# A change to a kernel

A Trainium2 kernel in Tile for eight cores. Each change is traced through the code before it is run; then its result is given, and at the end why.

## The inputs

From the reference program:

~~~python
D_MODEL = 1024
BATCH = 1
SEQ = 512
DEPTH = 1
EPS = 1e-5
SSD_EXPAND = 2
D_SSD = SSD_EXPAND * D_MODEL
SSD_HEAD_DIM = 64
SSD_HEADS = D_SSD // SSD_HEAD_DIM
SSD_GROUPS = 4
SSD_STATE = 128
SSD_CONV = 4
SSD_CHUNK = 128
D_CONV_IN = D_SSD + 2 * SSD_GROUPS * SSD_STATE
POOL_WINDOWS = (2, 4, 8, 16)
N_POOL_GROUPS = len(POOL_WINDOWS)
D_POOL = D_MODEL
POOL_GROUP_DIM = D_POOL // N_POOL_GROUPS
N_BRANCHES = 2
IN_SPLITS = (D_SSD, D_CONV_IN, SSD_HEADS, D_POOL, N_BRANCHES * D_MODEL)
D_IN_PROJ = sum(IN_SPLITS)
N_EXPERTS = 32
TOP_K = 4
D_EXPERT = D_MODEL
SWIGLU_LIMIT = 7.0
SWIGLU_ALPHA = 1.702
MOE_BLOCK = 128
kernel_name = 'hybrid_ssd_pool_moe_adaln_block'
_first_inputs = setup_float32
~~~

The reference program's inputs, by name, type and shape, before any split over the cores:

~~~text
x: bfloat16 [1, 512, 1024]
c: bfloat16 [1, 1024]
w_ada: bfloat16 [1, 1024, 6144]
b_ada: bfloat16 [1, 6144]
norm_mix_w: bfloat16 [1, 1024]
w_in: bfloat16 [1, 1024, 8224]
conv_w: bfloat16 [1, 4, 3072]
conv_b: bfloat16 [1, 3072]
dt_bias: bfloat16 [1, 32]
a_log: bfloat16 [1, 32]
d_skip: bfloat16 [1, 32]
ssd_norm_w: bfloat16 [1, 2048]
w_ssd_out: bfloat16 [1, 2048, 1024]
w_pool: bfloat16 [1, 4, 256, 256]
pool_scale: bfloat16 [1, 1024]
w_pool_out: bfloat16 [1, 1024, 1024]
w_out: bfloat16 [1, 1024, 1024]
norm_ffn_w: bfloat16 [1, 1024]
w_router: bfloat16 [1, 1024, 32]
b_router: bfloat16 [1, 32]
w_gu: bfloat16 [1, 32, 1024, 2048]
b_gu: bfloat16 [1, 32, 2048]
w_down: bfloat16 [1, 32, 1024, 1024]
b_down: bfloat16 [1, 32, 1024]
norm_final_w: bfloat16 [1024]
~~~

## The kernel

This version passes the check below. Parts that the changes do not touch are left out, as marked.

~~~python
import ml_dtypes
import numpy as np
from concourse import bass, mybir
BF = mybir.dt.bfloat16
F32 = mybir.dt.float32
I32 = mybir.dt.int32
AF = mybir.ActivationFunctionType
OP = mybir.AluOpType
GROUPS = [list(range(8))]
EPS = 1e-5
ET = mybir.EngineType
W8 = ("core_a", "core_b", "hbm")
W4 = ("core_a", "core_b")
Z0, XS0, B0, C0, DT0, U0, G0 = 0, 2048, 4096, 4608, 5120, 5152, 6176
def input_shard_spec():
    return {
        "w_ada": (None, None, W8),
        "b_ada": (None, W8),
        "dt_bias": (None, W8),
        "a_log": (None, W8),
        "d_skip": (None, W8),
        "ssd_norm_w": (None, W8),
# ... lines 23 to 31 left out
def pool_table():
    tab = np.zeros((4, 128, 3, 128), np.float32)
    for g, w in enumerate((2, 4, 8, 16)):
        full = np.zeros((256, 256), np.float32)
        for t in range(256):
            lo = max(0, t - w + 1)
            full[t, lo : t + 1] = 1.0 / min(t + 1, w)
            full[t, t] -= 1.0
        tab[g, :, 0, :] = full[:128, :128].T
        tab[g, :, 1, :] = full[128:, 128:].T
        tab[g, :, 2, :] = full[128:, :128].T
    return tab.reshape(512, 384).astype(ml_dtypes.bfloat16)
def bc(ap, axis, n):
    ap = ap.unsqueeze(axis)
    shape = list(ap.shape)
    shape[axis] = n
    return ap.broadcast_to(shape)
def kernel(tc, ins, outs):
    nc = tc.nc
    out = outs[0]
    V = nc.vector
    S = nc.scalar
    P = nc.gpsimd
    T = nc.tensor
# ... lines 56 to 83 left out
    ):
        def ps(shape, dt=F32):
            return psp.tile(shape, dt, name="ps", tag="ps")
        def mm(o, l, r, start=True, stop=True):
            return T.matmul(o, l, r, start=start, stop=stop)
        nrs = [0]
        def rsqrt(t, alloc=None):
            shape = list(t.shape)
            nrs[0] += 1
            alloc = alloc or (lambda n: per.tile(shape, F32, name=n))
# ... lines 94 to 102 left out
        hm = per.tile([128, 1], F32, name="hm")
        P.memset(hm[:], -0.5)
        def rsq(t):
            n, m = t.shape
            P.tensor_tensor(t[:], t[:], hm[0:n, 0:1].broadcast_to([n, m]), OP.pow)
        wu = []
        def load(i, n, t=None, on=None):
            t = t or ring.tile([128, 8, 1024], BF, name="wu")
# ... lines 111 to 127 left out
        def after(inst, on):
            tc.add_manual_dep(
                inst.ins,
                on.ins.name,
                mybir.DependencyInfo(mybir.DependencyClass.Sync, mybir.DependencyReason.DATA),
                reason="keep the queue short for an exchange",
            )
        def rows(ap):
            return ap.rearrange("(k p) -> k p", p=128)
        cc_ = per.tile([128, 8], BF, name="cc_")
        with nc.allow_non_contiguous_dma(reason="one column per 128 values"):
            S.dma_start(out=cc_[:], in_=ins["c"][0].rearrange("(k p) -> p k", p=128))
        CB = per.tile([128, 640], BF, name="CB")
        CF = per.tile([128, 541], F32, name="CF")
        S.dma_start(out=CB[:], in_=cb_d[:, :])
        U1f, ONf, IDf, IOf = (CF[:, i * 128 : (i + 1) * 128] for i in range(4))
        IDb, ONb, USb, NEGb, IOb = (CB[:, i * 128 : (i + 1) * 128] for i in range(5))
        vr = per.tile([64, 128], BF, name="vr")
        def row8(r, ap):
            P.dma_start(out=vr[r : r + ap.shape[0], :], in_=ap)
        with tc.sbuf_pool(name="mix", bufs=1) as mx:
            off = [0]
            def at(shape, dt, name, o=None):
                n = int(np.prod(shape[1:])) * mybir.dt.size(dt)
                n = (n + 31) // 32 * 32
                if o is None:
                    o = off[0]
                    off[0] += n
                return mx.tile(shape, dt, name=name, offset=o)
# ... lines 157 to 173 left out
            DI = at([128, 4, 128], BF, "DI")
# ... lines 175 to 179 left out
            def tnt(name, i, dt=BF):
                return at([128, 512], dt, f"{name}{i}", t0o + 2048 * i)
# ... lines 182 to 197 left out
            cw = per.tile([4, 512], BF, name="cw")
            cbrow = per.tile([1, 512], BF, name="cbrow")
# ... lines 200 to 205 left out
            sm = per.tile([128, 12], BF, name="sm")
            for i, k in enumerate(("dt_bias", "a_log", "d_skip")):
                P.dma_start(out=sm[:, 4 * i : 4 * i + 4], in_=ins[k][0].partition_broadcast(128))
            WX, WB, WC, WD, WU, WZ, WG = 0, 256, 384, 512, 516, 644, 900
# ... lines 210 to 213 left out
            with tc.manual_schedule(engines={ET.DVE, ET.PE}):
                ch = per.tile([128, 8], F32, name="ch")
                th = per.tile([128, 8], F32, name="th")
                cact = per.tile([128, 8], BF, name="cact")
                S.activation(th[:], cc_[:], AF.Tanh, scale=0.5)
                V.tensor_scalar(ch[:], cc_[:], 0.5, None, op0=OP.mult)
                V.scalar_tensor_tensor(cact[:], th[:], 1.0, ch[:], op0=OP.add, op1=OP.mult)
                ssx = per.tile([128, 4], F32, name="ssx")
                rx = per.tile([128, 4], F32, name="rx")
                for t in range(4):
                    if t % 2:
                        V.scalar_tensor_tensor(tmpx[1][:], xt[:, t, :], 1.0, xt[:, t, :], op0=OP.mult, op1=OP.mult, accum_out=ssx[:, t : t + 1])
                    else:
                        S.activation(tmpx[0][:], xt[:, t, :], AF.Square, accum_out=ssx[:, t : t + 1])
                V.tensor_scalar(rx[:], ssx[:], 1.0 / 1024, EPS, op0=OP.mult, op1=OP.add)
                rsqrt(rx)
                for t in range(4):
                    if t:
                        V.tensor_scalar(xt[:, t, :], xt[:, t, :], rx[:, t : t + 1], None, op0=OP.mult)
                    else:
                        S.activation(xt[:, t, :], xt[:, t, :], AF.Copy, scale=rx[:, t : t + 1])
                vc = per.tile([128, 34], F32, name="vc")
                pm = [ps([128, 6]) for _ in range(2)]
                pxs = []
                def matvec(hf):
                    for i in range(6):
                        for k in range(4 * hf, 4 * hf + 4):
                            mm(pm[hf][:, i : i + 1], wada[:, k, i * 128 : (i + 1) * 128], cact[:, k : k + 1], k % 4 == 0, k % 4 == 3)
                def xpose(d):
                    px = ps([128, 2, 512], BF)
                    pxs.append(px)
                    for dd in range(2):
                        for t in range(4):
                            T.transpose(px[:, dd, t * 128 : (t + 1) * 128], xt[:, t, (d + dd) * 128 : (d + dd + 1) * 128], IDb)
                matvec(0)
                xpose(0)
                xpose(2)
                matvec(1)
                pv = ps([128, 34], BF)
                T.transpose(pv[:], vr[0:34, :], IDb[0:34, 0:34])
                V.tensor_copy(vc[:], pv[:])
                xpose(4)
                xpose(6)
                modo = per.tile([128, 6], F32, name="modo")
                V.tensor_tensor(modo[:], pm[0][:], vc[:, 24:30], OP.add)
                modi = V.tensor_tensor(modo[:], pm[1][:], modo[:], OP.add)
            mod = per.tile([128, 8, 6], F32, name="mod")
            with tc.collective(replica_groups=GROUPS, shared_outs=[mod[:]], sems=1) as cc:
                inc = cc.remote_dma_broadcast_einops(mod[:], modo[:], remote_sem=cc.sems[0], repeat="R p f -> S p R f")
                cc.wait_inc(cc.sems[0], inc, acquire=[mod[:]])
            ld = nc.sync.dma_start(out=wi[:, :, WB : WB + 128], in_=win[:, :, bass.ds(g_sp * 128 + B0, 128)])
            after(ld, modi)
# ... lines 266 to 268 left out
            wr = per.tile([128, 8, 32], BF, name="wr")
            nc.sync.dma_start(out=wr[:], in_=ins["w_router"][0].rearrange("(k p) n -> p k n", p=128))
            brb = per.tile([64, 32], BF, name="brb")
# ... lines 272 to 278 left out
            bgr = per.tile([96, 128], BF, name="bgr")
            nc.sync.dma_start(out=bgr[0:64, :], in_=ins["b_gu"][0].rearrange("e (f p) -> (e f) p", p=128))
            nc.sync.dma_start(out=bgr[64:96, :], in_=ins["b_down"][0].rearrange("e (f p) -> (e f) p", p=128))
            wo = ring.tile([128, 8, 1024], BF, name="wu")
# ... lines 283 to 288 left out
            aTh = per.tile([96, 128], BF, name="aTh")
            P.memset(aTh[:], 0.0)
            P.memset(up[:, :, 0:3], 0.0)
            onr = per.tile([1, 512], BF, name="onr")
            P.memset(onr[:], 1.0)
            cbh = per.tile([1, 512], BF, name="cbh")
            P.tensor_scalar(cbh[:], cbrow[:], 0.5, None, op0=OP.mult)
            dtb = per.tile([128, 4], F32, name="dtb")
            Ab = per.tile([128, 4], F32, name="Ab")
            Df = per.tile([128, 4], F32, name="Df")
# ... lines 299 to 302 left out
            for j in range(4):
                T.transpose(pcw[:, 4 * j : 4 * j + 4], cw[:, j * 128 : (j + 1) * 128], IDb[0:4, 0:4])
            cwc = per.tile([128, 16], F32, name="cwc")
            V.tensor_scalar(cwc[:], pcw[:], 0.5, None, op0=OP.mult)
            P.tensor_tensor(dg[:, 8:16], bc(IDb, 1, 8), bc(cwc[:, 8:16], 2, 128), OP.mult)
            P.tensor_tensor(dg[:, 0:8], bc(IDb, 1, 8), bc(cwc[:, 0:8], 2, 128), OP.mult)
            P.tensor_tensor(DI[:], bc(IDb, 1, 4), bc(Df[:], 2, 128), OP.mult)
            mv = mod[:].rearrange("p a b -> p (a b)")
            shm, scm, gam, shf, scf, gaf = (mv[:, i * 8 : (i + 1) * 8] for i in range(6))
            am = per.tile([128, 8], F32, name="am")
            af = per.tile([128, 8], F32, name="af")
            gah = per.tile([128, 8], F32, name="gah")
            V.scalar_tensor_tensor(am[:], scm, 1.0, vc[:, 0:8], op0=OP.add, op1=OP.mult)
            for k in range(8):
                px = pxs[k // 2][:, k % 2, :]
                if k in (1, 3, 6):
                    S.activation(hT[:, k, :], px, AF.Identity, bias=shm[:, k : k + 1], scale=am[:, k : k + 1])
                else:
                    V.tensor_scalar(hT[:, k, :], px, am[:, k : k + 1], shm[:, k : k + 1], op0=OP.mult, op1=OP.add)
            def proj(p, col, k0=0):
                for k in range(8):
                    mm(p, wi[:, k, col : col + 128], hT[:, k, :], k == 0, k == 7)
            def proj_up(j):
                pu = ps([128, 512])
                proj(pu[:], j * 128)
                if j % 2:
                    S.copy(up[:, j, 3:515], pu[:])
                else:
                    V.tensor_copy(up[:, j, 3:515], pu[:])
            BC = at([128, 2, 512], BF, "BC", base + 4096)
            eo = [base + 6144]
            def ate(shape, dt, name):
                n = int(np.prod(shape[1:])) * mybir.dt.size(dt)
                eo[0] += n
                assert eo[0] <= end - 1024
                return at(shape, dt, name, eo[0] - n)
            def conv_bc(j):
                pb = ps([128, 512])
                for k in range(4):
                    mm(pb[:], dg[:, 4 * j + k, :], up[:, j, k : k + 512], k == 0, False)
                mm(pb[:], cbh[:, j * 128 : (j + 1) * 128], onr[:], False, True)
                tn = tnt("tnh", j - 2)
                S.activation(tn[:], pb[:], AF.Tanh)
                V.scalar_tensor_tensor(BC[:, j - 2, :], tn[:], 1.0, pb[:], op0=OP.add, op1=OP.mult)
            ut = at([128, 4, 128], BF, "ut", end - 1024)
            dtr = per.tile([128, 4, 4], F32, name="dtr")
# ... lines 349 to 356 left out
            dta = per.tile([128, 4, 4], F32, name="dta")
            dt = per.tile([128, 4, 4], F32, name="dt")
            aa = per.tile([128, 4, 4], F32, name="aa")
            V.scalar_tensor_tensor(dta[:], dtr[:], -1.0, dtr[:], op0=OP.mult, op1=OP.max)
            S.activation(dta[:], dta[:], AF.Exp, scale=-1.0)
            S.activation(dta[:], dta[:], AF.Ln, bias=1.0)
            V.scalar_tensor_tensor(dt[:], dtr[:], 0.0, dta[:], op0=OP.max, op1=OP.add)
# ... lines 364 to 373 left out
            nac = per.tile([128, 16], F32, name="nac")
            dte = per.tile([128, 16], F32, name="dte")
            cde = per.tile([128, 16], F32, name="cde")
# ... lines 377 to 380 left out
            rem = per.tile([16, 128], F32, name="rem")
# ... lines 382 to 393 left out
            def decay(c):
                pl = ps([128, 4, 128])
                sc = sel[:, 4 * c : 4 * c + 4, :]
                V.tensor_tensor(sc, sc, bc(aTh[:], 1, 4), OP.mult)
                mm(pl[:], ONb[0:96, :], sc)
                if c:
                    e_ = ea[c % 2]
                    S.activation(e_[:], pl[:], AF.Exp)
                    V.tensor_tensor(Ce[c][:], e_[:], bc(BC[:, 1, c * 128 : (c + 1) * 128], 1, 4), OP.mult)
                T.matmul(pl[:], IDb, negb, start=False, stop=True, skip_group_check=True)
                for h in range(4):
                    S.activation(dec[c][:, h, :], pl[:, h, :], AF.Exp, bias=nac[:, 4 * c + h : 4 * c + h + 1])
            decay(0)
            xs = ate([128, 4, 256], BF, "xs")
            X = ate([128, 16, 64], BF, "X")
# ... lines 409 to 411 left out
            def conv_xs(t2):
                px = ps([128, 2, 256])
                for tt in range(2):
                    t = 2 * t2 + tt
                    for j in range(2):
                        o = px[:, tt, j * 128 : (j + 1) * 128]
                        for k in range(4):
                            mm(o, up[:, j, t * 128 + k : t * 128 + k + 128], dg[:, 4 * j + k, :], k == 0, False)
                        mm(o, onr[:, 0:128], cbh[:, j * 128 : (j + 1) * 128], False, True)
                pxv = px[:].rearrange("p a b -> p (a b)")
                tn = tnt("tnx", t2)
# ... lines 423 to 430 left out
            def zgate(j):
                pz = ps([128, 512])
                proj(pz[:], WZ + j * 128)
                tn = tnt("tnz", j)
                S.activation(tn[:], pz[:], AF.Tanh, scale=0.5)
                V.scalar_tensor_tensor(zs[:, j, :], tn[:], 1.0, pz[:], op0=OP.add, op1=OP.mult)
            conv_xs(0)
# ... lines 438 to 440 left out
            for t in range(3):
                T.transpose(pbt[:, t, :], BC[:, 0, t * 128 : (t + 1) * 128], IDb)
            S.copy(Bt[:], pbt[:])
            pcb = ps([128, 4, 128])
# ... lines 445 to 452 left out
            for j in range(2):
                T.transpose(pwt[:, j, :], wpl[:, j * 128 : (j + 1) * 128], IDb)
            for j in range(2):
                V.tensor_scalar(wplT[:, j, :], pwt[:, j, :], vc[:, 32 + j : 33 + j], None, op0=OP.mult)
# ... lines 457 to 465 left out
            MT = [at([128, 4, 128], BF, f"MT{i}", t0o + 2048 * (i % 2) + 1024) for i in range(4)]
            def mt(c):
                V.tensor_tensor(MT[c][:], dec[c][:], bc(CBt[:, c, :], 1, 4), OP.mult)
            def state(c):
# ... lines 470 to 472 left out
                if c == 0:
                    V.tensor_copy(dst, pst[:])
                else:
                    V.tensor_tensor(
                        dst.rearrange("p (h q) -> p h q", h=4),
# ... lines 478 to 484 left out
            def ychunk(c):
                for h in range(4):
                    o = py[h // 2][64 * (h % 2) : 64 * (h % 2) + 64, c * 128 : (c + 1) * 128]
                    hq = slice(h * 64, h * 64 + 64)
                    mm(o, xs[:, c, hq], DI[:, h, :], True, False)
                    mm(o, X[:, 4 * c + h, :], MT[c][:, h, :], False, c == 0)
                    if c:
                        mm(o, hs[:, c - 1, hq], Ce[c][:, h, :], False, True)
            state(0)
            mt(0)
# ... lines 495 to 507 left out
            for j in range(2):
                V.tensor_tensor(yT[:, j, :], py[j][:], zs[:, j, :], OP.mult)
                S.activation(yq[:, j, :], yT[:, j, :], AF.Square)
            pbg = ps([128, 96], BF)
            T.transpose(pbg[:], bgr[:], IDb[0:96, 0:96])
            bgc = per.tile([128, 96], F32, name="bgc")
            V.tensor_copy(bgc[:], pbg[:])
            xT = per.tile([128, 8, 64], F32, name="xT")
            pxo = ps([128, 8, 64], BF)
            for k in range(8):
                T.transpose(pxo[:, k, :], xo[:, k * 128 : (k + 1) * 128], IDb[0:64, 0:64])
            S.copy(xT[:], pxo[:])
            for j in range(2):
                P.tensor_scalar(wso[:, j, :], wso[:, j, :], vc[:, 30 + j : 31 + j], None, op0=OP.mult)
            pT = at([128, 512], BF, "pT", dgo + 1024)
            sqs = xch.tile([128, 8, 128], F32, name="sqs", tag="sqs")
            gs = sqs[:].bitcast(BF)
            tng = [at([128, 512], F32, f"tng{i}", base + 2048 * i) for i in range(2)]
            def gate(j):
                pg = ps([128, 512])
                proj(pg[:], WG + j * 128)
                S.activation(tng[j][:], pg[:], AF.Tanh, scale=0.5)
                V.tensor_scalar(
                    gs[:, :, 128 + j * 64 : 192 + j * 64], tng[j][:].rearrange("p (r t) -> p r t", r=8), 1.0, None, op0=OP.add
                )
# ... lines 533 to 538 left out
            sqr = xch.tile([128, 8, 128], F32, name="sqr", tag="sqr")
            send2 = xch.tile([128, 8, 512], BF, name="send2", tag="send")
            recv2 = xch.tile([128, 8, 512], BF, name="recv2", tag="recv")
            wo_ = [0]
            def atw(shape, dt, name):
                n = (int(np.prod(shape[1:])) * mybir.dt.size(dt) + 31) // 32 * 32
                wo_[0] += n
                assert wo_[0] <= hTo + 8192
                return at(shape, dt, name, wo_[0] - n)
            send1 = atw([128, 8, 512], BF, "send1")
            recv1 = atw([128, 8, 512], BF, "recv1")
            def spread(d, dst, p):
                dst = dst[:, :, d * 64 : (d + 1) * 64]
                src = p[:].rearrange("p (r t) -> p r t", r=8)
                return V.tensor_copy(dst, src) if d % 2 else S.copy(dst, src)
            V.scalar_tensor_tensor(af[:], scf, 1.0, vc[:, 8:16], op0=OP.add, op1=OP.mult)
            V.tensor_scalar(gah[:], gam, 0.5, None, op0=OP.mult)
# ... lines 556 to 559 left out
            dsh = [at([128, 8, 128], BF, f"dsh{i}", base + 16384 + 2048 * i) for i in range(2)]
            P.tensor_tensor(dsh[0][:], bc(IDb, 1, 8), bc(shh[:], 2, 128), OP.mult)
            P.tensor_tensor(dsh[1][:], bc(IDb, 1, 8), bc(shl[:], 2, 128), OP.mult)
            wrf = atw([128, 8, 32], F32, "wrf")
            wra = atw([128, 8, 32], F32, "wra")
            P.tensor_copy(wrf[:], wr[:])
            V.tensor_tensor(wra[:], wrf[:], bc(af[:], 2, 32), OP.mult)
            with tc.manual_schedule(engines={ET.DVE, ET.PE}):
                pat = "R P S F -> S P R F"
                with tc.collective(replica_groups=GROUPS, shared_outs=[sqr[:], recv2[:], recv1[:]], sems=3) as cc:
                    inc0 = cc.remote_dma_broadcast_einops(sqr[:], sqs[:], remote_sem=cc.sems[0], rearrange=pat)
                    for d in range(8):
                        pp = ps([128, 512])
                        for j in range(2):
                            mm(pp[:], wso[:, j, d * 128 : (d + 1) * 128], yT[:, j, :], j == 0, j == 1)
                        spread(d, send2, pp)
                    cc.wait_inc(cc.sems[0], inc0, acquire=[sqr[:]])
                    inc2 = cc.remote_dma_broadcast_einops(recv2[:], send2[:], remote_sem=cc.sems[1], rearrange=pat)
                    ppl = ps([128, 512])
                    for t in range(4):
                        o = ppl[:, t * 128 : (t + 1) * 128]
                        mm(o, ut[:, t, :], ptab[:, 0 if t == 0 else 1, :], True, t == 0)
                        if t:
                            mm(o, ut[:, t - 1, :], ptab[:, 2, :], False, True)
                    V.tensor_copy(pT[:], ppl[:])
                    for d in range(8):
                        pp = ps([128, 512])
                        mm(pp[:], wcomb[:, d * 128 : (d + 1) * 128], pT[:])
                        sd = send1[:, :, d * 64 : (d + 1) * 64]
                        src = pp[:].rearrange("p (r t) -> p r t", r=8)
                        if d in (1, 4, 6):
                            V.tensor_copy(sd, src)
                        else:
                            sp1 = S.copy(sd, src)
                    inc1 = cc.remote_dma_broadcast_einops(recv1[:], send1[:], remote_sem=cc.sems[2], rearrange=pat)
                    load(3, 4, None, sp1)
                    rsg = atw([128, 4, 64], F32, "rsg")
# ... lines 597 to 604 left out
                    for n in range(2):
# ... lines 606 to 608 left out
                        S.copy(shrow[:, n * 512 : (n + 1) * 512], psh[:])
                    cc.wait_inc(cc.sems[1], inc2, acquire=[recv2[:]])
                    cc.wait_inc(cc.sems[2], inc1, acquire=[recv1[:]])
                gates = sqr[:].bitcast(BF)[:, :, 128:256].rearrange("p r (a t) -> p r a t", a=2)
                yg = at([128, 4, 512], BF, "yg", base)
                for g in range(4):
                    p = ps([128, 512])
                    for a in range(2):
                        mm(p[:], IDb, recv2[:, 2 * g + a, 0:512], a == 0, a == 1)
                    V.tensor_tensor(yg[:, g, :].rearrange("p (a t) -> p a t", a=8), p[:].rearrange("p (a t) -> p a t", a=8), bc(rsg[:, g, :], 1, 8), OP.mult)
                pyp = ps([128, 512])
                for r in range(8):
                    mm(pyp[:], IDb, recv1[:, r, :], r == 0, r == 7)
                pys = ps([128, 512])
                for g in range(4):
                    mm(pys[:], IDb, yg[:, g, :], g == 0, g == 3)
                mixp = atw([128, 8, 64], F32, "mixp")
                mixs = atw([128, 8, 64], F32, "mixs")
                def gated(dst, p, g):
                    V.tensor_tensor(
                        dst[:].rearrange("p (r a) t -> p r a t", a=2), p[:].rearrange("p (r a t) -> p r a t", r=4, a=2), g, OP.mult
                    )
# ... lines 631 to 640 left out
            x1 = per.tile([128, 8, 64], F32, name="x1")
            x1a = at([128, 8, 64], F32, "x1a", base + 5120)
            x1q = at([128, 8, 64], BF, "x1q", base + 7168)
            for n in range(2):
                h = slice(4 * n, 4 * n + 4)
                for d in range(4 * n, 4 * n + 4):
                    V.scalar_tensor_tensor(x1[:, d], po[:, d], gah[:, d : d + 1], xT[:, d], op0=OP.mult, op1=OP.add)
                S.activation(x1q[:, h], x1[:, h], AF.Square)
                V.tensor_tensor(x1a[:, h], x1[:, h], bc(af[:, h], 2, 64), OP.mult)
            with tc.manual_schedule(engines={ET.PE}):
                pss = ps([64, 1])
                plg = ps([64, 32])
# ... lines 653 to 660 left out
            r2 = per.tile([64, 1], F32, name="r2")
            V.tensor_scalar(r2[:], pss[:], 1.0 / 1024, EPS, op0=OP.mult, op1=OP.add)
            rsq(r2)
            send3g = xch.tile([64, 32], F32, name="send3g")
            send3 = xch.tile([64, 1024], BF, name="send3", tag="send3")
            lg = per.tile([64, 32], F32, name="lg")
            def h2n(n):
                ns = slice(n * 512, n * 512 + 512)
                V.scalar_tensor_tensor(send3[:, ns], ph[n][:], r2[:], shrow[:, ns], op0=OP.mult, op1=OP.add)
            m8 = per.tile([64, 8], F32, name="m8")
            nm = per.tile([64, 1], F32, name="nm")
            ex = per.tile([64, 32], F32, name="ex")
            sx = per.tile([64, 1], F32, name="sx")
            with tc.manual_schedule(engines={ET.DVE}):
                V.scalar_tensor_tensor(lg[:], plg[:], r2[:], lgc[:], op0=OP.mult, op1=OP.add)
                V.max(m8[:], lg[:])
# ... lines 677 to 683 left out
            w4 = ring.tile([128, 8, 1024], BF, name="wu")
        with (
            tc.sbuf_pool(name="moe", bufs=1, reuse_waits="tile") as mo,
            tc.sbuf_pool(name="tmp", bufs=2, reuse_waits="tile") as tp,
        ):
            H2 = mo.tile([128, 4, 1024], BF, name="H2")
            gall = mo.tile([128, 4, 32], F32, name="gall")
            pat = "R (q p) f -> S (R p) q f"
            with tc.collective(replica_groups=GROUPS, shared_outs=[gall[:], H2[:]], sems=2) as cc:
                inc0 = cc.remote_dma_broadcast_einops(gall[:], send3g[:], remote_sem=cc.sems[0], repeat=pat, sizes={"q": 4})
                inc1 = cc.remote_dma_broadcast_einops(H2[:], send3[:], remote_sem=cc.sems[1], repeat=pat, sizes={"q": 4})
                cc.wait_inc(cc.sems[0], inc0, acquire=[gall[:]])
                cc.wait_inc(cc.sems[1], inc1, acquire=[H2[:]])
            go = mo.tile([128, 4, 4], F32, name="go")
            mk = mo.tile([128, 4, 4], BF, name="mk")
            posm = mo.tile([128, 16], F32, name="posm")
            posb = mo.tile([128, 16], BF, name="posb")
            posx = mo.tile([128, 16], BF, name="posx")
            Sel = mo.tile([128, 4, 384], BF, name="Sel")
            SelX = mo.tile([128, 4, 4, 64], BF, name="SelX")
            cnt = mo.tile([1, 5], I32, name="cnt")
            o1 = mo.tile([1, 4], F32, name="o1")
            o2 = mo.tile([1, 4], F32, name="o2")
            os_ = mo.tile([1, 2], F32, name="os_")
            ghl = mo.tile([128, 16, 2], BF, name="ghl")
            pp = ps([128, 2, 16])
            mkf = mk[:].rearrange("p a b -> p (a b)")
            gof = go[:].rearrange("p a b -> p (a b)")
            with tc.manual_schedule(engines={ET.DVE}):
                V.tensor_scalar(mk[:], gall[:, :, bass.ds(pid_dve * 4, 4)], 0.0, None, op0=OP.is_gt)
                V.tensor_copy(go[:], gall[:, :, bass.ds(pid_dve * 4, 4)])
                mm(pp[:, 0, :], USb, mkf, True, False)
                for q in range(3):
                    n = 3 - q
                    mm(pp[:, 0, 4 * (q + 1) : 16], ONb, bc(mk[:, q, :], 1, n), False, q == 2)
                for q in range(4):
                    mm(pp[:, 1, 0:4], ONb, mk[:, q, :], q == 0, q == 3)
# ... lines 721 to 738 left out
                for q in range(4):
                    V.tensor_tensor(SelX[:, q], bc(IOb[:, 0:64], 1, 4), bc(posx[:, 4 * q : 4 * q + 4], 2, 64), OP.is_equal)
            arm_i = nc.values_load(cnt[0:1, 4:5], min_val=0, max_val=16)
            tc.switch_hint({mybir.EngineType.PE: arm_i}, 17, "moe")
            load(4, 1, w4, seli)
            for i in (5, 6):
                load(i, 1, mo.tile([128, 8, 1024], BF, name=f"wu{i}"), seli)
            XeT = mo.tile([128, 8, 4, 160], BF, name="XeT")
            for d in range(8):
                px = ps([128, 384])
                for q in range(4):
                    mm(px[:], H2[:, q, d * 128 : (d + 1) * 128], Sel[:, q, :], q == 0, q == 3)
                pxv = px[:].rearrange("p (e j) -> p e j", e=4)
                if d % 2:
                    V.tensor_copy(XeT[:, d, :, 0:96], pxv)
                else:
                    S.copy(XeT[:, d, :, 0:96], pxv)
            SelT = mo.tile([128, 3, 512], BF, name="SelT")
            pgs = ps([128, 3, 8])
            ghq = ghl[:].rearrange("p (q e) s -> p q (e s)", q=4)
            for j in range(3):
                pt = ps([128, 512], BF)
                js = slice(128 * j, 128 * j + 128)
                for q in range(4):
                    T.transpose(pt[:, q * 128 : (q + 1) * 128], Sel[:, q, js], IDb)
                    mm(pgs[:, j, :], Sel[:, q, js], ghq[:, q, :], q == 0, q == 3)
                S.copy(SelT[:, j, :], pt[:])
            gsm = mo.tile([128, 3, 8], F32, name="gsm")
            gsl = mo.tile([128, 3], F32, name="gsl")
            V.tensor_tensor(gsm[:], pgs[:], CF[:, 513:537].rearrange("p (a b) -> p a b", a=3), OP.mult)
            V.tensor_reduce(gsl[:], gsm[:], axis=mybir.AxisListType.X, op=OP.add)
            acc = xch.tile([128, 8, 512], BF, name="acc", tag="send")
            YT = mo.tile([128, 8, 384], BF, name="YT")
            Ya = xch.tile([128, 2, 1024], BF, name="Ya", tag="sqs")
            Yb = xch.tile([128, 2, 1024], BF, name="Yb", tag="sqr")
            SX = xch.tile([128, 2, 512], BF, name="SX", tag="send3")
            Y = [Ya[:, 0, :], Ya[:, 1, :], Yb[:, 0, :], Yb[:, 1, :]]
            def up_(e, xe, n, act, halves):
                m = 4 if n <= 128 else 2
                for hf2 in halves:
                    wg = wu[3 * e + hf2]
                    for f0 in range(0, 4, m):
                        pgl = ps([128, m, n])
                        pln = ps([128, m, n])
                        for s, pg in enumerate((pgl, pln)):
                            for f in range(m):
                                c = 512 * s + (f0 + f) * 128
                                for k in range(8):
                                    mm(pg[:, f, :], wg[:, k, c : c + 128], xe(k), k == 0, k == 7)
                        gl, tt, ln = (
                            tp.tile([128, 512], BF, name=x)[:, 0 : m * n].rearrange("p (f t) -> p f t", f=m) for x in ("gl", "tt", "ln")
                        )
                        o = e * 16 + 4 * hf2 + f0
                        V.tensor_tensor(gl, pgl[:], bc(bgc[:, o : o + m], 2, n), OP.add)
                        V.tensor_scalar(gl, gl, 7.0, None, op0=OP.min)
                        S.activation(tt, gl, AF.Tanh, scale=0.851)
                        V.scalar_tensor_tensor(gl, tt, 1.0, gl, op0=OP.add, op1=OP.mult)
                        V.tensor_tensor(ln, pln[:], bc(bgc[:, o + 8 : o + 8 + m], 2, n), OP.add)
                        V.tensor_scalar(ln, ln, -7.0, 7.0, op0=OP.max, op1=OP.min)
                        o = 4 * hf2 + f0
                        V.scalar_tensor_tensor(act[:, o : o + m, 0:n], ln, 1.0, gl, op0=OP.add, op1=OP.mult)
            def down(e, n, act, ydst):
                m = 4 if n <= 128 else 2
                wd = wu[3 * e + 2]
                for d0 in range(0, 8, m):
                    pd = ps([128, m, n])
                    for d in range(d0, d0 + m):
                        for f in range(8):
                            mm(pd[:, d - d0, :], wd[:, f, d * 128 : (d + 1) * 128], act[:, f, 0:n], f == 0, f == 7)
                        for dst, lo, hi in ydst:
                            S.activation(dst(d), pd[:, d - d0, lo:hi], AF.Identity, scale=0.5, bias=bgc[:, 64 + 8 * e + d : 65 + 8 * e + d])
            def untr(src, dst, gcol, n):
                pt = ps([128, 1024], BF)
                for d in range(8):
                    T.transpose(pt[0:n, d * 128 : (d + 1) * 128], src(d), IDb)
                S.activation(dst[:, 0:512], pt[0:n, 0:512], AF.Copy, scale=gcol)
                V.tensor_scalar(dst[:, 512:1024], pt[0:n, 512:1024], gcol, None, op0=OP.mult)
            def accd(d):
                return acc[:, :, d * 64 : (d + 1) * 64].rearrange("p r (q t) -> p q r t", q=4)
            def add_scaled(d, src):
                t = tp.tile([128, 512], BF, name="gl")[:].rearrange("p (q r t) -> p q r t", q=4, r=8)
                V.tensor_scalar(t, src, gaf[:, d : d + 1], None, op0=OP.mult)
                V.tensor_tensor(accd(d), accd(d), t, OP.add)
            def overflow(e, lo, n):
                sel2 = tp.tile([128, 4, 128], BF, name="sel2", bufs=1)
                pos2 = tp.tile([128, 16], F32, name="pos2", bufs=1)
                V.tensor_scalar(pos2[:], posm[:], -1.0 * lo, None, op0=OP.add)
                for q in range(4):
                    V.tensor_scalar(sel2[:, q, 0:n], IOf[:, 0:n], pos2[:, 4 * q + e : 4 * q + e + 1], None, op0=OP.is_equal)
                xe2 = tp.tile([128, 8, 128], BF, name="xe2", tag="YTx1", bufs=1)
                for d2 in range(2):
                    px = ps([128, 4, 128])
                    for d in range(4):
                        for q in range(4):
                            mm(px[:, d, 0:n], H2[:, q, (4 * d2 + d) * 128 : (4 * d2 + d + 1) * 128], sel2[:, q, 0:n], q == 0, q == 3)
                    V.tensor_copy(xe2[:, 4 * d2 : 4 * d2 + 4, 0:n], px[:, :, 0:n])
                pg2 = ps([128, 2])
                pt = ps([128, 512], BF)
                for q in range(4):
                    T.transpose(pt[0:n, q * 128 : (q + 1) * 128], sel2[:, q, 0:n], IDb)
                    mm(pg2[0:n, :], sel2[:, q, 0:n], ghl[:, 4 * q + e, :], q == 0, q == 3)
                selT2 = tp.tile([128, 512], BF, name="selT2", bufs=1)
                S.copy(selT2[0:n, :], pt[0:n, :])
                g2 = tp.tile([128, 1], F32, name="g2", bufs=1)
                V.tensor_reduce(g2[0:n, :], pg2[0:n, :], axis=mybir.AxisListType.X, op=OP.add)
                yT2 = tp.tile([128, 8, 128], BF, name="yT2", tag="YX", bufs=1)
                y2 = tp.tile([128, 1024], BF, name="y2", bufs=1)
                act = tp.tile([128, 8, 160], BF, name="act")
                up_(e, lambda k: xe2[:, k, 0:n], n, act, (0, 1))
                down(e, n, act, [(lambda d: yT2[:, d, 0:n], 0, n)])
                untr(lambda d: yT2[:, d, 0:n], y2[0:n, :], g2[0:n, :], n)
                for d in range(8):
                    pc = ps([128, 512])
                    mm(pc[:], y2[0:n, d * 128 : (d + 1) * 128], selT2[0:n, :])
                    pcv = pc[:].rearrange("p (q r t) -> p q r t", q=4, r=8)
                    add_scaled(d, pcv)
            def experts(arm):
                del wu[7:]
                todo = list(range(7, 12))
                more = [e for e in range(4) if arm < 16 and arm >> e & 1]
                pairs = [more[i : i + 2] for i in range(0, len(more), 2)]
                xt_ = []
                if arm == 16:
                    cv = [nc.values_load(cnt[0:1, e : e + 1], min_val=0, max_val=512) for e in range(4)]
                    P.memset(acc[:], 0.0)
                for es in pairs:
                    m = 64 * len(es)
# ... lines 866 to 874 left out
                    for a, e in enumerate(es):
                        r = slice(64 * a, 64 * a + 64)
                        for q in range(4):
                            T.transpose(pt[r, q * 128 : (q + 1) * 128], SelX[:, q, e, :], IDb)
                            mm(pgx[r, :], SelX[:, q, e, :], ghq[:, q, :], q == 0, q == 3)
                    SelTx = SX[:, i, :]
                    S.copy(SelTx[0:m, :], pt[0:m, :])
                    gx = tp.tile([128, 1], F32, name=f"gx{i}", bufs=1)
# ... lines 883 to 885 left out
                    YTx = tp.tile([128, 8, 128], BF, name=f"YTx{i}", tag="YX" if i == 0 else "YTx1", bufs=1)
                    Yx = Y[3] if i else tp.tile([128, 1024], BF, name="Yx0", tag="y2", bufs=1)
                    xt_.append((es, m, SelTx, gx, YTx, Yx))
                def main(e):
                    return lambda d: YT[:, d, 96 * e : 96 * e + 96]
                pcs = {}
                def part(d, todo_, last=False):
                    if d not in pcs:
                        pcs[d] = ps([128, 512])
                        first = True
                    else:
                        first = False
                    for i, (l, r) in enumerate(todo_):
                        mm(pcs[d][:], l(d), r, first and i == 0, last and i == len(todo_) - 1)
                def blk(j):
                    return (lambda d: Y[j][:, d * 128 : (d + 1) * 128], SelT[:, j, :])
                early, late = [], []
                acts = {}
                def up(e, halves):
                    if e not in acts:
                        acts[e] = tp.tile([128, 8, 160], BF, name="act")
                    up_(e, lambda k: XeT[:, k, e, 0 : nn[e]], nn[e], acts[e], halves)
                nn = [160 if e in more else 96 for e in range(4)]
                up(0, (0, 1))
                for e in range(4):
                    if e < 3 and arm < 16:
                        up(e + 1, (0,))
                    dsts = [(main(e), 0, 96)]
                    for es, m, SelTx, gx, YTx, Yx in xt_:
                        if e in es:
                            o = 64 * es.index(e)
                            dsts.append((lambda d, o=o, YTx=YTx: YTx[:, d, o : o + 64], 96, 160))
                    down(e, nn[e], acts[e], dsts)
                    if arm == 16:
                        with tc.If(cv[e] > 96):
                            overflow(e, 96, 64)
                            with tc.If(cv[e] > 160):
                                for lo in (160, 288, 416):
                                    overflow(e, lo, 128 if lo < 416 else 96)
                    for i in todo[: 3 if e == 0 else 2]:
                        load(i, 1, wu[i - 7])
                    todo = todo[3 if e == 0 else 2 :]
                    if e < 3:
                        up(e + 1, (1,) if arm < 16 else (0, 1))
                    if e == 3:
                        for d in range(5):
                            part(d, early)
                    if e:
                        j = e - 1
                        js = slice(128 * j, 128 * j + 128)
                        untr(lambda d: YT[:, d, js], Y[j], gsl[:, j : j + 1], 128)
                        (early if e < 3 else late).append(blk(j))
                    for es, m, SelTx, gx, YTx, Yx in xt_:
                        if es[-1] == e:
                            untr(lambda d: YTx[:, d, 0:m], Yx[0:m, :], gx[0:m, :], m)
                            (early if e < 3 else late).append((lambda d, Yx=Yx, m=m: Yx[0:m, d * 128 : (d + 1) * 128], SelTx[0:m, :]))
                for d in range(8):
                    part(d, late if d in pcs else early + late, True)
                    src = pcs[d][:].rearrange("p (q r t) -> p q r t", q=4, r=8)
                    if arm == 16:
                        add_scaled(d, src)
                    elif d % 2:
                        V.tensor_scalar(accd(d), src, gaf[:, d : d + 1], None, op0=OP.mult)
                    else:
                        S.activation(accd(d), src, AF.Copy, scale=gaf[:, d : d + 1])
            for arm in tc.Switch(arm_i, 17, hint="moe"):
                experts(arm)
            recv4 = xch.tile([128, 8, 512], BF, name="recv4", tag="recv")
            pf = [ps([128, 4, 64]) for _ in range(2)]
            pfv = [p[:].rearrange("p a b -> p (a b)") for p in pf]
            for n in range(2):
                mm(pfv[n], IDf, x1[:, 4 * n : 4 * n + 4].rearrange("p a b -> p (a b)"), True, False)
            with tc.collective(replica_groups=GROUPS, shared_outs=[recv4[:]], sems=1) as cc:
                inc = cc.remote_dma_broadcast_einops(recv4[:], acc[:], remote_sem=cc.sems[0], rearrange="R P S F -> S P R F")
                cc.wait_inc(cc.sems[0], inc, acquire=[recv4[:]])
            x2q = tp.tile([128, 8, 64], BF, name="x2q", tag="selT2", bufs=1)
            x2w = tp.tile([128, 8, 64], BF, name="x2w", tag="y2", bufs=1)
            rsum = tp.tile([128, 2, 512], BF, name="rsum", tag="YTx1", bufs=1)
            r3 = mo.tile([64, 1], F32, name="r3")
            send5 = mo.tile([64, 4, 256], BF, name="send5")
            fin = ring.tile([64, 4, 8, 256], BF, name="wu")
            with tc.manual_schedule(engines={ET.DVE, ET.PE}):
                V.tensor_tensor(rsum[:, 0, :], recv4[:, 6, :], recv4[:, 7, :], OP.add)
                P.tensor_tensor(rsum[:, 1, :], recv4[:, 4, :], recv4[:, 5, :], OP.add)
                for n in range(2):
                    h = slice(4 * n, 4 * n + 4)
                    hc = slice(256 * n, 256 * n + 256)
                    for r in range(4):
                        mm(pfv[n], IDb, recv4[:, r, hc], False, False)
                    mm(pfv[n], IDb, rsum[:, 0, hc], False, False)
                    mm(pfv[n], IDb, rsum[:, 1, hc], False, True)
                    V.tensor_tensor(x2w[:, h], pf[n][:], bc(vc[:, 16 + 4 * n : 20 + 4 * n], 2, 64), OP.mult)
                    S.activation(x2q[:, h], pf[n][:], AF.Square)
                pss = ps([64, 1])
                ph = [ps([64, 2, 256], BF) for _ in range(2)]
                for n in range(2):
                    for k in range(4 * n, 4 * n + 4):
                        mm(pss[:], x2q[:, k, :], ONb[:, 0:1], k == 0, k == 7)
                    for k in range(4):
                        T.transpose(ph[n][:, k // 2, 128 * (k % 2) : 128 * (k % 2) + 128], x2w[:, 4 * n + k, :], IDb)
                V.tensor_scalar(r3[:], pss[:], 1.0 / 1024, EPS, op0=OP.mult, op1=OP.add)
                rsq(r3)
                for k in range(2):
                    V.tensor_scalar(send5[:, k, :], ph[0][:, k, :], r3[:], None, op0=OP.mult)
                for k in range(2):
                    S.activation(send5[:, 2 + k, :], ph[1][:, k, :], AF.Copy, scale=r3[:])
            with tc.collective(replica_groups=GROUPS, shared_outs=[fin[:]], sems=4) as cc:
                incs = [
                    cc.remote_dma_broadcast_einops(fin[:, n], send5[:, n, :], remote_sem=cc.sems[n], repeat="R p f -> S p R f")
                    for n in (0, 2, 1, 3)
                ]
                for i, n in enumerate((0, 2, 1, 3)):
                    cc.wait_inc(cc.sems[n], incs[i], acquire=[fin[:, n]])
            ov = out[0].rearrange("(r q) (n d) -> n q r d", q=64, n=4)
            for n in (0, 2, 1, 3):
                (nc.sync if n % 2 == 0 else nc.scalar).dma_start(out=ov[n], in_=fin[:, n])
~~~

## The check

Each version is built for the chip and then run in the instruction-level simulator with its race detector on. The run must end, and the outputs must be finite and agree with the reference within bounds. A version can fail by a data race, a semaphore race, a deadlock, NaN or inf, wrong values, a read of memory that it has not written, or a refusal by the build. The simulator fills memory that was never written with NaN and refuses most reads of bytes that still belong to an earlier tile. Tile gives a tile its slot at its first write; tiles of one tag take their slots in the order in which the code first writes them, while other ready work may be reordered; a deadlock over slots is found when the kernel is built.

## Change 1, to the kernel above

~~~diff
--- before.py
+++ after.py
@@ -767,7 +767,8 @@
             gsl = mo.tile([128, 3], F32, name="gsl")
             V.tensor_tensor(gsm[:], pgs[:], CF[:, 513:537].rearrange("p (a b) -> p a b", a=3), OP.mult)
             V.tensor_reduce(gsl[:], gsm[:], axis=mybir.AxisListType.X, op=OP.add)
-            acc = xch.tile([128, 8, 512], BF, name="acc", tag="send")
+            acc = xch.tile([128, 2, 8, 256], BF, name="acc", tag="send")
+            recv4 = xch.tile([128, 2, 8, 256], BF, name="recv4", tag="recv")
             YT = mo.tile([128, 8, 384], BF, name="YT")
             Ya = xch.tile([128, 2, 1024], BF, name="Ya", tag="sqs")
             Yb = xch.tile([128, 2, 1024], BF, name="Yb", tag="sqr")
@@ -814,7 +815,7 @@
                 S.activation(dst[:, 0:512], pt[0:n, 0:512], AF.Copy, scale=gcol)
                 V.tensor_scalar(dst[:, 512:1024], pt[0:n, 512:1024], gcol, None, op0=OP.mult)
             def accd(d):
-                return acc[:, :, d * 64 : (d + 1) * 64].rearrange("p r (q t) -> p q r t", q=4)
+                return acc[:, d // 4, :, d % 4 * 64 : d % 4 * 64 + 64].rearrange("p r (q t) -> p q r t", q=4)
             def add_scaled(d, src):
                 t = tp.tile([128, 512], BF, name="gl")[:].rearrange("p (q r t) -> p q r t", q=4, r=8)
                 V.tensor_scalar(t, src, gaf[:, d : d + 1], None, op0=OP.mult)
@@ -939,25 +940,30 @@
                         if es[-1] == e:
                             untr(lambda d: YTx[:, d, 0:m], Yx[0:m, :], gx[0:m, :], m)
                             (early if e < 3 else late).append((lambda d, Yx=Yx, m=m: Yx[0:m, d * 128 : (d + 1) * 128], SelTx[0:m, :]))
-                for d in range(8):
-                    part(d, late if d in pcs else early + late, True)
-                    src = pcs[d][:].rearrange("p (q r t) -> p q r t", q=4, r=8)
-                    if arm == 16:
-                        add_scaled(d, src)
-                    elif d % 2:
-                        V.tensor_scalar(accd(d), src, gaf[:, d : d + 1], None, op0=OP.mult)
-                    else:
-                        S.activation(accd(d), src, AF.Copy, scale=gaf[:, d : d + 1])
+                with tc.collective(replica_groups=GROUPS, shared_outs=[recv4[:]], sems=2) as cc:
+                    incs = []
+                    for d in range(8):
+                        part(d, late if d in pcs else early + late, True)
+                        src = pcs[d][:].rearrange("p (q r t) -> p q r t", q=4, r=8)
+                        if arm == 16:
+                            add_scaled(d, src)
+                        elif d % 2:
+                            V.tensor_scalar(accd(d), src, gaf[:, d : d + 1], None, op0=OP.mult)
+                        else:
+                            S.activation(accd(d), src, AF.Copy, scale=gaf[:, d : d + 1])
+                        if d % 4 == 3:
+                            n = d // 4
+                            incs.append(
+                                cc.remote_dma_broadcast_einops(recv4[:, n], acc[:, n], remote_sem=cc.sems[n], rearrange="R P S F -> S P R F")
+                            )
+                    for n in range(2):
+                        cc.wait_inc(cc.sems[n], incs[n], acquire=[recv4[:, n]])
             for arm in tc.Switch(arm_i, 17, hint="moe"):
                 experts(arm)
-            recv4 = xch.tile([128, 8, 512], BF, name="recv4", tag="recv")
             pf = [ps([128, 4, 64]) for _ in range(2)]
             pfv = [p[:].rearrange("p a b -> p (a b)") for p in pf]
             for n in range(2):
                 mm(pfv[n], IDf, x1[:, 4 * n : 4 * n + 4].rearrange("p a b -> p (a b)"), True, False)
-            with tc.collective(replica_groups=GROUPS, shared_outs=[recv4[:]], sems=1) as cc:
-                inc = cc.remote_dma_broadcast_einops(recv4[:], acc[:], remote_sem=cc.sems[0], rearrange="R P S F -> S P R F")
-                cc.wait_inc(cc.sems[0], inc, acquire=[recv4[:]])
             x2q = tp.tile([128, 8, 64], BF, name="x2q", tag="selT2", bufs=1)
             x2w = tp.tile([128, 8, 64], BF, name="x2w", tag="y2", bufs=1)
             rsum = tp.tile([128, 2, 512], BF, name="rsum", tag="YTx1", bufs=1)
@@ -965,17 +971,20 @@
             send5 = mo.tile([64, 4, 256], BF, name="send5")
             fin = ring.tile([64, 4, 8, 256], BF, name="wu")
             with tc.manual_schedule(engines={ET.DVE, ET.PE}):
-                V.tensor_tensor(rsum[:, 0, :], recv4[:, 6, :], recv4[:, 7, :], OP.add)
-                P.tensor_tensor(rsum[:, 1, :], recv4[:, 4, :], recv4[:, 5, :], OP.add)
                 for n in range(2):
                     h = slice(4 * n, 4 * n + 4)
                     hc = slice(256 * n, 256 * n + 256)
+                    V.tensor_tensor(rsum[:, 0, hc], recv4[:, n, 6, :], recv4[:, n, 7, :], OP.add)
+                    P.tensor_tensor(rsum[:, 1, hc], recv4[:, n, 4, :], recv4[:, n, 5, :], OP.add)
                     for r in range(4):
-                        mm(pfv[n], IDb, recv4[:, r, hc], False, False)
+                        mm(pfv[n], IDb, recv4[:, n, r, :], False, False)
                     mm(pfv[n], IDb, rsum[:, 0, hc], False, False)
                     mm(pfv[n], IDb, rsum[:, 1, hc], False, True)
+                    if n:
+                        S.activation(x2q[:, h], pf[n][:], AF.Square)
                     V.tensor_tensor(x2w[:, h], pf[n][:], bc(vc[:, 16 + 4 * n : 20 + 4 * n], 2, 64), OP.mult)
-                    S.activation(x2q[:, h], pf[n][:], AF.Square)
+                    if not n:
+                        S.activation(x2q[:, h], pf[n][:], AF.Square)
                 pss = ps([64, 1])
                 ph = [ps([64, 2, 256], BF) for _ in range(2)]
                 for n in range(2):
~~~

### Trace

1. Hunks in order.
 - Hunk 1: `acc` becomes [128, 2, 8, 256] (tag "send"). `recv4` becomes [128, 2, 8, 256] (tag "recv") and is declared before the Switch.
 - Hunk 2: `accd(d)` indexes half `d // 4` and columns `d % 4 * 64`.
 - Hunk 3: the exchange moves into `experts(arm)`, with two semaphores and one send per half. The old collective and its wait go.
 - Hunk 4: the final sums read `recv4[:, n, r, :]`. The `rsum` adds are split by `hc` and move into the loop. The Square for n = 1 moves ahead of its `x2w`.

2. Sizes. The old `acc` row is 8·512·2 = 8192 bytes, and the new one is 2·8·256·2 = 8192. `recv4` is also 8192 before and after, the same as `recv2` under tag "recv". No space grows. Tag "recv" gets `recv2` and then `recv4`, in the same order as before. `recv2` is last read by `mm(p[:], IDb, recv2[:, 2 * g + a, 0:512], ...)` in the mix section, long before `experts`. No reader of the old tile is held up behind the new one, so there is no slot cycle.

3. Does `accd` still name each element once?
 - d = 0 gives `acc[:, 0, :, 0:64]`, d = 3 gives `acc[:, 0, :, 192:256]`, d = 4 gives `acc[:, 1, :, 0:64]`, and d = 7 gives `acc[:, 1, :, 192:256]`.
 - The slice is [128, 8, 64], rearranged with q = 4 and t = 16 to [128, 4, 8, 16]. That equals `src` from `pcs[d][:].rearrange("p (q r t) -> p q r t", q=4, r=8)`, where 4·8·16 = 512.
 - All 2·4·64 columns of all 8 destinations are written, so no unwritten byte is sent.

4. Is half 0 complete when sent? The send sits under `if d % 4 == 3`, so n = 0 follows the writes for d = 0..3 and n = 1 follows d = 4..7. In arms 0 to 15 those writes alternate ScalarE (`S.activation(accd(d), ...)` for even d) and VectorE (odd d). The send reads `acc[:, n]`, so Tile has a read-after-write on both engines. Later writes at d = 4..7 go to `acc[:, 1]`, disjoint bytes from the first send. Even a conservative write-after-read edge would only delay d = 4, because the send needs nothing from d = 4.

5. Arm 16. `P.memset(acc[:], 0.0)` comes at the start of the arm. `overflow` calls `add_scaled` inside the `tc.If` blocks, all within the e loop. That loop ends before the collective opens. The last `add_scaled(d, src)` for d = 0..3 precedes send 0, and no accumulation into `acc[:, 0]` follows it. No update is lost.

6. Exchange shape. The source `acc[:, n]` is [128, 8, 256], and `recv4[:, n]` is the same. The pattern "R P S F -> S P R F" has P = 128, S = 8 and F = 256 on the source and gives P, R = 8, F on the destination. Two increments use `cc.sems[0]` and `cc.sems[1]`, one per half, so neither half's completions can fill the other's count. The Trainium skill's DMA page warns of exactly that for two DMAs in flight on one semaphore. `cc.wait_inc(cc.sems[n], incs[n], acquire=[recv4[:, n]])` runs for both n, so all of `recv4` is acquired before the arm ends.

7. Can cores in different arms exchange? `arm_i` comes from `cnt`, computed from that core's four experts through `pid_dve * 4`, so arms may differ between cores. `experts` is called for 17 arms and each call opens its own `tc.collective(... sems=2)`. A core in arm 0 may therefore send to a core in arm 5.
 - Data address: `recv4` is one tile declared outside the Switch, so the name is common to all arms.
 - Semaphores: if the arms' `cc.sems` were distinct numbers, an arm-5 core would wait on counts that an arm-0 sender never raises, and the run would hang. If scopes that close reuse the same semaphores, every arm matches.
 - The printed code does not settle the numbering. The Trainium skill does not say. This stays open as the largest risk, but no printed line shows distinct numbers.

8. Can the arms block one another by order? Every path through `experts` has both sends and both waits outside any `if arm` test, so each core sends twice and waits twice. Both sends come before either wait in the text, and no send needs a peer's data. Slower arms only delay the others. There is no local cycle.

9. After the Switch. `pf` is seeded by `mm(pfv[n], IDf, x1[...], True, False)`, which needs `x1` only. The removed collective's wait has its replacement inside the arm, so the readers of `recv4` below come after both acquires. Each `pf[n]` is its own `ps` tile. Two live tiles never share a bank, so one group's start flag does not clear the other's bits.

10. Values of the tail.
 - For n = 0, `hc` is 0:256. `rsum[:, 0, 0:256]` is rows 6 + 7 and `rsum[:, 1, 0:256]` is rows 4 + 5. Matmuls for r = 0..3 take `recv4[:, 0, r, :]`, 256 columns, matching the 4·64 of `pfv[0]`.
 - For n = 1, `hc` is 256:512, with `recv4[:, 1, ...]`. Column d·64 of the old layout maps to half d // 4.
 - All eight ranks are added once, and the last matmul of each group closes with stop True. Both halves of `rsum` are written before they are read.

11. Engine order in the manual block.
 - DVE: rsum0 n = 0, x2w n = 0, rsum0 n = 1, x2w n = 1. PE: the sums for n = 0, then those for n = 1.
 - x2w n = 0 waits for PE n = 0, which needs rsum n = 0 only. PE n = 1 needs rsum n = 1, which follows x2w n = 0. The chain runs forward without a cycle.
 - GpSimd adds SBUF operands only, and its write is `rsum[:, 1, hc]`. It touches no PSUM.

12. Square for n = 1. ScalarE now reads `pf[1]` before VectorE reads the same bank. Tile serializes the two engines on one bank in program order, so x2w n = 1 waits for that Square. The Square waits only for PE n = 1. For n = 0 the order is as before. `pss` reads all of `x2q` after both Squares.

13. Weighing. Layout, coverage, sums, tile slots and engine order all close. The riskiest new access is the remote write into `recv4[:, n]` from a core in another arm. `cc.wait_inc(cc.sems[n], incs[n], acquire=[recv4[:, n]])`, present in every arm, closes it provided the arms' semaphores coincide. If they did not, a hang would come first, or a refusal of a collective in a branch. The forecast is a pass, with moderate confidence.

Verdict before the run: it passes the check (chance of passing: 57 in 100).

### Result

The version failed with a semaphore race.

~~~text
concourse.bass_interp.WorkerRaceCondition: Worker process crashed during simulation: 1 (exit code 1)
Worker 1 raised bass_rust.SemaphoreRace: core 6 (I-7876) increments semaphore 101:collective_0_88 from 32 to 34 and is ordered neither after PE (I-50474)'s wait for it >= 32 nor after Pool (I-49224) (incremented it to 32), which that wait counted: on hardware it may land first and be what that wait saw instead.
~~~

## Trying a fix

Step 9 names it: each arm opens its own `sems=2` scope. Core 6's I-7876, likely a send in its arm, adds 2 to semaphore 101; Pool's I-49224, likely join padding, already made 32, so PE's I-50474 passes. All arms need one scope, opened before `tc.Switch`.

~~~diff
--- before.py
+++ after.py
@@ -941,24 +941,24 @@
                             untr(lambda d: YTx[:, d, 0:m], Yx[0:m, :], gx[0:m, :], m)
                             (early if e < 3 else late).append((lambda d, Yx=Yx, m=m: Yx[0:m, d * 128 : (d + 1) * 128], SelTx[0:m, :]))
-                with tc.collective(replica_groups=GROUPS, shared_outs=[recv4[:]], sems=2) as cc:
-                    incs = []
-                    for d in range(8):
-                        part(d, late if d in pcs else early + late, True)
-                        src = pcs[d][:].rearrange("p (q r t) -> p q r t", q=4, r=8)
-                        if arm == 16:
-                            add_scaled(d, src)
-                        elif d % 2:
-                            V.tensor_scalar(accd(d), src, gaf[:, d : d + 1], None, op0=OP.mult)
-                        else:
-                            S.activation(accd(d), src, AF.Copy, scale=gaf[:, d : d + 1])
-                        if d % 4 == 3:
-                            n = d // 4
-                            incs.append(
-                                cc.remote_dma_broadcast_einops(recv4[:, n], acc[:, n], remote_sem=cc.sems[n], rearrange="R P S F -> S P R F")
-                            )
-                    for n in range(2):
-                        cc.wait_inc(cc.sems[n], incs[n], acquire=[recv4[:, n]])
-            for arm in tc.Switch(arm_i, 17, hint="moe"):
-                experts(arm)
+                incs = []
+                for d in range(8):
+                    part(d, late if d in pcs else early + late, True)
+                    src = pcs[d][:].rearrange("p (q r t) -> p q r t", q=4, r=8)
+                    if arm == 16:
+                        add_scaled(d, src)
+                    elif d % 2:
+                        V.tensor_scalar(accd(d), src, gaf[:, d : d + 1], None, op0=OP.mult)
+                    else:
+                        S.activation(accd(d), src, AF.Copy, scale=gaf[:, d : d + 1])
+                    if d % 4 == 3:
+                        n = d // 4
+                        incs.append(
+                            cc.remote_dma_broadcast_einops(recv4[:, n], acc[:, n], remote_sem=cc.sems[n], rearrange="R P S F -> S P R F")
+                        )
+                for n in range(2):
+                    cc.wait_inc(cc.sems[n], incs[n], acquire=[recv4[:, n]])
+            with tc.collective(replica_groups=GROUPS, shared_outs=[recv4[:]], sems=2) as cc:
+                for arm in tc.Switch(arm_i, 17, hint="moe"):
+                    experts(arm)
             pf = [ps([128, 4, 64]) for _ in range(2)]
             pfv = [p[:].rearrange("p a b -> p (a b)") for p in pf]
~~~

One scope gives all 17 arms the same two semaphores. Each arm announces one equal count on each, so no arm needs padding and a sender's arm no longer matters to the receiver. Both sends stay in the arms, each after its half. The new risk is a scope that spans the Switch: the build may refuse sends on an outer scope, or its bookkeeping of `recv4` and ready signals may not follow the arms. Tile sizes and the tail are unchanged. Chance of passing: 66 in 100.

The patched version passed the check.

The pass confirms that one scope around the Switch cures the fault; the patched version was not run on a chip. Both sends and both announcements stay in the arms, so nothing of the change is given up. It is step 7 of the trace, not step 9, that names the separate scopes. The run does not test the readings marked "likely". No other printed arm opens a collective.

## Why change 1 failed

By the settled facts, a read after the join waits for the largest count over the arms, and the join pads the others up to it. A peer's increments follow its own arm. With a scope for each arm, a core pads at the join the semaphores that belong to the arms it did not take, while a peer in such an arm raises them by its sends. That fits the message: the padding makes 32, and core 6's 2 come on top, ordered after neither the wait nor the padding. The message does not name the roles of the two instructions. Before the change, one exchange after the Switch kept `arm_i` out of the count.

The message says the increment may land first on hardware, but neither it nor the code shows wrong bytes; not run. If the reading of the padding is right, PE could pass its wait before core 6's data has landed.

The trace in hindsight. Step 7 stood at the right place: "Can cores in different arms exchange?". It saw 17 scopes and per-core arms, then left the semaphore numbering open and considered only a hang. Step 13 turned the open question into a pass: the wait "closes it provided the arms' semaphores coincide". That condition was never tested. The counts announced per arm also have to agree with what peers in other arms add, and in the patched version they do.

Step 8 misread `cc.wait_inc` as something each core executes ("waits twice"). It only declares a count, and readers such as `mm(pfv[n], IDb, recv4[:, n, r, :], False, False)` wait after the join. Step 6 made the same mistake when it said that the call "runs for both n, so all of `recv4` is acquired before the arm ends", and step 9 repeated it for the readers of `recv4`. The place of the call was not the fault: the patched version still has it in each arm.

The printed code showed the warning: `sems=2` opened inside a function traced 17 times, against one scope after the Switch before. The sizes, layout and engine order of steps 2 to 5 and 10 to 12 hold. Besides the hang, step 13 named a refusal of a collective in a branch; the run showed neither.

To carry over. When a change moves a collective into the arms of a Switch whose arm differs between cores, check that all arms share one scope's semaphores and announce equal counts on each, because a peer's increments come from its own arm.
